# A change to a kernel

A Trainium2 kernel in raw Bass. Each change is traced through the code before it is run; then its result is given, and at the end why.

## The inputs

From the reference program:

~~~python
D_MODEL = 2048
BATCH = 1
SEQ = 256
DEPTH = 1
DEC_BATCH = 8
DEC_SEQ = 1
PAST_LEN = 2048
PAGE_SIZE = 128
NSA_HEADS = 16
NSA_KV_HEADS = 2
NSA_GROUP = NSA_HEADS // NSA_KV_HEADS
NSA_DH = 64
CMP_BLOCK = 32
CMP_STRIDE = 16
CMP_SPAN = CMP_BLOCK // CMP_STRIDE
CMP_HIDDEN = 64
SEL_BLOCK = 64
SEL_TOPK = 16
SEL_FORCE = 1.0e6
NSA_WINDOW = 512
DIL_PAIRS = ((128, 1), (512, 4), (2048, 16))
DIL_GROUPS = len(DIL_PAIRS)
DIL_HPG = 4
DIL_HEADS = DIL_GROUPS * DIL_HPG
DIL_DH = 128
ROPE_THETA = 500000.0
ROPE_FRACTION = 4
RMS_EPS = 1e-6
D_FF = ((8 * D_MODEL + 3 * 256 - 1) // (3 * 256)) * 256
Q_BLOCK = 128
NEG_INF = -1e30
NSA_Q_W = NSA_HEADS * NSA_DH
NSA_KV_W = 3 * 2 * NSA_KV_HEADS * NSA_DH
NSA_GATE_W = 3 * NSA_HEADS
DIL_QKV_W = 3 * DIL_HEADS * DIL_DH
MERGE_W = 2 * D_MODEL
PROJ_W = NSA_Q_W + NSA_KV_W + NSA_GATE_W + DIL_QKV_W + MERGE_W
DIL_OUT_W = DIL_HPG * DIL_DH
kernel_name = 'adaln_nsa_dilated_parallel_decoder_step'
~~~

The reference program's inputs, by name, type and shape:

~~~text
x_prompt: float32 [1, 256, 2048]
x_sample: float32 [8, 1, 2048]
cache_cmp_kv: float32 [1, 160, 128, 2, 2, 64]
cache_sel_kv: float32 [1, 160, 128, 2, 2, 64]
cache_win_kv: float32 [1, 8, 512, 2, 2, 64]
cache_dil1_kv: float32 [1, 8, 128, 2, 4, 128]
cache_dil2_kv: float32 [1, 8, 512, 2, 4, 128]
cache_dil3_kv: float32 [1, 8, 2048, 2, 4, 128]
page_table: int32 [8, 16]
c_prompt: float32 [1, 2048]
c_sample: float32 [8, 2048]
w_ada: float32 [1, 2048, 12288]
b_ada: float32 [1, 12288]
norm1_g: float32 [1, 2048]
w_in: float32 [1, 2048, 10544]
cmp_w1: float32 [1, 2, 32, 64, 64]
cmp_w2: float32 [1, 2, 64, 64]
cmp_pe: float32 [1, 2, 32, 64]
w_br_nsa: float32 [1, 1024, 2048]
w_br_dil: float32 [1, 512, 2048]
w_out: float32 [1, 2048, 2048]
norm2_g: float32 [1, 2048]
w_gate: float32 [1, 2048, 5632]
w_up: float32 [1, 2048, 5632]
w_down: float32 [1, 5632, 2048]
normf_g: float32 [2048]
~~~

## The kernel

This version passes the check below. Parts that the changes do not touch are left out, as marked.

~~~python
from contextlib import ExitStack
import numpy as np
import concourse.bass as bass
import concourse.mybir as mybir
from concourse.alu_op_type import AluOpType as ALU
F32 = mybir.dt.float32
F32R = mybir.dt.float32r
I32 = mybir.dt.int32
U32 = mybir.dt.uint32
ACT = mybir.ActivationFunctionType
AX = mybir.AxisListType
P = 128
# ... lines 13 to 118 left out
class Signal:
    def __init__(self, sem, seen):
        self.sem, self.seen, self.marks, self.n = sem, seen, {}, 0
    def mark(self, *key, by=1):
        self.n += by
        if key:
            assert key not in self.marks, key
            self.marks[key] = self.n
        return self.sem, by
    def at(self, *key):
        if self.seen is None:
            return self.sem, 1
        return self.sem, self.seen[key]
# ... lines 132 to 149 left out
def program(nc, i_, o_, ctx, seen):
# ... lines 151 to 158 left out
    mem = ctx.enter_context(nc.sbuf_tensor("mem", [P, WORDS], F32))
# ... lines 160 to 165 left out
    def part(words, at=None):
# ... lines 167 to 169 left out
        assert a + words <= WORDS, (a + words, WORDS)
# ... lines 171 to 211 left out
    assert top[0] == CMP0 + 2 * 16 * 64
# ... lines 213 to 215 left out
    assert top[0] == CMP0 + CMP_W
# ... lines 217 to 226 left out
    cbsh = mem[:, ctop:ctop + 508]
    chid = mem[:, ctop + 508:ctop + 1016]
    cgl = mem[:, ctop + 1016:ctop + 1524]
    kTcP = mem[:, tmV0:tmV0 + 512].rearrange("p (j n) -> p j n", j=4)
    pbsh, phid, pgl = (mem[:, tmV0 + 512 + 64 * n:tmV0 + 576 + 64 * n].rearrange("p (j n) -> p j n", j=4) for n in range(3))
    pgv = mem[:, tmV0 + 704:tmV0 + 704 + 4 * NBP]
    cmp_p = tmN[:, :, 0:2, :].rearrange("p q j f -> p q (j f)")[:, :, 0:H * NBP].rearrange("p q (x n) -> p q x n", n=NBP)
    cmp_stat = small[:, 40:72].rearrange("p (q x) -> p q x", q=QT)
    cos_at = CONST["cos_nsa"][0]
    cmp_pt = mem[:, cos_at:cos_at + 8 * P].rearrange("p (q f) -> p q f", q=QT)
    class Zone:
        def __init__(self, a, words):
            self.a, self.end = a, a + words
        def take(self, words):
            a = self.a
            self.a += words
            assert self.a <= self.end, (self.a, self.end)
            return a
    def at(a, words):
        return mem[:, a:a + words]
    z_qk, z_dqk = Zone(qk0, (G + 3) * T), Zone(dqk0, 2 * DHEADS * T)
    z_tmn, z_tmv = Zone(dqk0 + 2 * DHEADS * T, QT * 6 * P), Zone(tmV0, QT * DHEADS * P)
    z_tmp, z_const, z_at = Zone(rstd0 + T, 4 * T), Zone(CONST_A, CONST["rowsel"][0] - CONST_A), Zone(at0, 2 * EW + 4 * P)
    slot3 = z_dqk.take(4096)
    c_sample = at(z_tmv.take(CONST["before"][0] - CONST_P), CONST["before"][0] - CONST_P)
    qb = at(z_tmv.take(B * 32), B * 32).rearrange("p (b r) -> p b r", r=32)
    qz = at(z_tmv.take(DHEADS * 64), DHEADS * 64).rearrange("p (j x) -> p j x", x=64)
    dqnew = at(z_tmv.take(96), 96).rearrange("p (j b) -> p j b", b=B)
    dknew = at(z_tmv.take(96), 96).rearrange("p (j b) -> p j b", b=B)
    knew = at(z_tmv.take(16), 16).rearrange("p (j b) -> p j b", b=B)
    pcmp, ptc = at(z_tmv.take(P), P), at(z_tmv.take(P), P)
    imp = at(z_tmv.take(4 * NSEL), 4 * NSEL)
    ranks = at(z_tmv.take(4 * NSEL), 4 * NSEL).rearrange("p (j i) -> p j i", i=NSEL)
    selx = at(z_tmv.take(P), P).rearrange("p (c j) -> p c j", c=4)
    am = at(z_tmv.take(P), P).rearrange("p (c j) -> p c j", c=4)
    gx = at(z_tmv.take(192), 192)
    gate12 = at(z_tmv.take(12), 12).rearrange("p (c r) -> p c r", r=3)
    stat_m, stat_d = (at(z_tmv.take(8), 8).rearrange("p (c r) -> p c r", r=2) for n in range(2))
    stat_n = at(z_tmv.take(2), 2)
    dstat = at(z_tmv.take(8), 8)
    st_m, st_w = (at(z_tmv.take(32), 32) for n in range(2))
    first = z_dqk.a
    before_c, rk = at(z_dqk.take(NSEL * NSEL), NSEL * NSEL), at(z_dqk.take(NSEL * NSEL), NSEL * NSEL).rearrange("p (j i) -> p j i", i=NSEL)
    z_dqk2 = Zone(first, z_dqk.end - first)
    win_at = [z_dqk2.take(1024), z_qk.take(1024), z_qk.take(1024)]
    win = [at(a, 1024).rearrange("p (t f) -> p t f", t=4) for a in win_at]
    SW = 656
    S = [at(z_qk.take(SW), SW), at(z_const.take(SW), SW)]
    PTW = 4 * P + P + 2 * P
    PTs = [at(z_const.take(PTW), PTW) for n in range(2)]
    Sw = at(z_at.take(256), 256).rearrange("p (c u r h) -> p c u r h", c=4, u=2, r=2)
    oR = at(z_at.take(2048), 2048).rearrange("p (c u r f) -> p c u r f", c=4, u=2, r=2)
    st_e = at(z_const.take(P), P)
    KSB = [z_tmp.take(512) for n in range(2)] + [z_tmn.take(512) for n in range(3)] + [z_dqk2.take(512) for n in range(2)]
    kcS, vcS = (at(CMP0 + n * B * P, B * P).rearrange("p (b n) -> p b n", n=P) for n in range(2))
    Ed, PTd = S[0][:, 0:408], PTs[0][:, 0:6 * P]
    oRd = [at(KSB[2], 1024).rearrange("p (b f) -> p b f", f=P), at(KSB[0], P)]
    USES = 16
    def g_slot(w):
        return slot3 if w % 4 == 0 else ring0 + (w % 4 - 1) * SLOT
    def page(b):
        return at(g_slot(b), SLOT).rearrange("p (t f) -> p t f", f=CW)
    def dil_rows(kv, b, g):
        a = g_slot(8 + 4 * kv + b // 2) + b % 2 * 1536 + g * 512
        return at(a, 512)
    def key_buffer(y):
        return at(KSB[y % 7], 512)
    prod = mem[:, region + KT * T:region + (KT + 4) * T].rearrange("p (j t) -> p j t", t=T)
    xs8 = gT[:, 0:B].unsqueeze(1)
    mT = mem[:, region:region + KT * T].rearrange("p (j t) -> p j t", t=T)
    fT = mem[:, region:region + FT * T].rearrange("p (j t) -> p j t", t=T)
    fourth = region + FT * T
    assert fourth + SLOT <= WORDS
    spare = fourth + SLOT
    dead_consts = CONST["cos_nsa"][0]
    def tiles_at(*runs):
        return [a + j * T for a, n in runs for j in range(n)]
    ffn_high = [spare, spare + 2048, spare + 4096 + 4 * T, dead_consts]
    h_high = tiles_at((oN0, 12), (spare + 4096, 4))
    siluP = part(KT * 32).rearrange("p (k c) -> p k c", c=32)
# ... lines 307 to 316 stand in the diff
    x_high = tiles_at((region + (KT + 4) * T, 24), (spare + 4096, 4))
    x_low = tiles_at((hT0, KT), (oN0, 12))
    m_low = tiles_at((region, KT))
    KD = FT // 4
    down_high = [spare, spare + KD * P, dead_consts, dead_consts + KD * P]
    F_EARLY = 6
    f_high = tiles_at((spare + 2 * KD * P, 4), (ffn_high[2] + 2048, 2), (hT0, 16), (oN0, 12), (spare + 2 * KD * P + 4 * T, 10))
    assert f_high[3] + T <= ffn_high[1] + 2048 <= h_high[12] and f_high[-1] + T <= f_high[4] and f_high[5] + T <= WORDS
    assert dead_consts + 2 * KD * P <= CONST_P + 96
    def half_chunk(a, k, f=0, n=P):
        return piece(a, k * n, F32R)[:, :].rearrange("p (k n) -> p k n", n=n)[:, :, f * P:(f + 1) * P]
    def half_tile(a):
        return piece(a, T, F32R)[:, :]
    def slot_at(s):
        return ring0 + s * SLOT if s < 3 else fourth
    c_rows = mem[:, region:region + D]
    c_sig = facA.rearrange("p j c -> p (j c)")
    x_tm = mem[:, region + 2 * D:region + 4 * D].rearrange("p (q f) -> p q f", q=QT)
    x_ts = mem[:, region + 4 * D:region + 5 * D]
    vec_rows = mem[:, region + 5 * D:region + 5 * D + 2 * P].rearrange("p (u f) -> p u f", u=2)
    assert region + 5 * D + 512 <= fourth
    ada_row = tmp.rearrange("p j t -> p (j t)")[:, 0:512]
    y_tm, y_ts = x_tm, x_ts
    KS0 = mem[:, fourth:fourth + 4096]
    first_pages = [mem[:, a:a + 4096] for a in (hT0, region, region + 4096)]
    def first_page(b):
        return first_pages[0 if b == 0 else 1 + (b - 1) % 2]
    kv_new = mem[:, spare:spare + 2 * B * P]
    kcS0, vcS0 = (kv_new[:, n * B * P:(n + 1) * B * P].rearrange("p (b n) -> p b n", n=P) for n in range(2))
    kv_kept = nc.dram_tensor("kv_kept", (P, 2 * B * P), F32, kind="Internal").ap()
    pages = ctx.enter_context(nc.sbuf_tensor("pages", [P, B], I32))
    runs = ctx.enter_context(nc.sbuf_tensor("runs", [P, B], U32))
    bank = [ctx.enter_context(nc.psum_tensor(f"bank{n}", [P, 512], F32)) for n in range(8)]
    const_loaded = sem("const_loaded")
    pe_, act_, dve_ = signal("pe_step"), signal("act_step"), signal("dve_step")
    outs_stored = signal("outs_stored")
    stage_stored = [signal(f"stage{s}_stored") for s in range(2)]
    cmp_stored, rows_stored = signal("cmp_stored"), signal("rows_stored")
    sample_const, order_loaded = sem("sample_const"), sem("order_of_blocks_loaded")
    slot_in = [signal(f"sample_slot{s}_in") for s in range(4)]
    slot_pages = [signal(f"sample_slot{s}_pages_in") for s in range(4)]
    const_rest, c_loaded, x_loaded, vec_loaded = sem("const_rest"), sem("c_loaded"), sem("x_loaded"), sem("vec_loaded")
    pages_loaded = sem("pages_loaded")
    cmp_loaded = sem("compression_weights_loaded")
    kv_stored, kv_loaded = sem("compressed_kv_stored"), sem("compressed_kv_loaded")
    proj_in = [signal(f"projection_weights{s}_in") for s in range(4)]
    pages_in = [signal(f"pages{s}_in") for s in range(3)]
    win_in = [signal(f"window{s}_in") for s in range(3)]
    caches_copied = signal("caches_copied")
    ada_in = [signal(f"ada_weights{s}_in") for s in range(4)]
    mg_high, mg_low, mg_half = sem("merge_high_parts"), sem("merge_low_parts"), sem("merge_halves_used")
    mg_sig, mg_kept = sem("merge_sigmoids"), sem("merge_kept")
    mg_t = sem("merge_products")
    wo_high, wo_low, wo_half = sem("wout_high_parts"), sem("wout_low_parts"), sem("wout_halves_used")
    wo_t, wo_kept = sem("wout_products"), sem("wout_kept")
    ff_silu, ff_kept = sem("ffn_silu"), sem("ffn_kept")
    ff_high, ff_low, ff_half = sem("ffn_high_parts"), sem("ffn_low_parts"), sem("ffn_halves_used")
    nf_sq, nf_sum, nf_total = sem("last_norm_squares"), sem("last_norm_summed"), sem("last_norm_total")
    dn_high, dn_low, dn_half = sem("down_high_parts"), sem("down_low_parts"), sem("down_halves_used")
    dn_t, dn_kept = sem("down_products"), sem("down_kept")
    w_ld = {ph: [sem(f"{ph}_loaded{s}") for s in range(4)] for ph in ("merge", "wout", "ffn", "down")}
    w_ada, w_in, w_out = i_["w_ada"][0], i_["w_in"][0], i_["w_out"][0]
    w_gate, w_up, w_down = i_["w_gate"][0], i_["w_up"][0], i_["w_down"][0]
    w_bn, w_bd = i_["w_br_nsa"][0], i_["w_br_dil"][0]
    def rows(w, c, n=CW):
        return w[:, c].rearrange("(k p) n -> p k n", p=P)
    def head_rows(kv, c):
        return w_bn[kv * G * DH:(kv + 1) * G * DH, c].rearrange("(k d) n -> d k n", d=DH)
    CHUNKS = [(C_GATE, 48)] + [(C_KV + P * j, P) for j in range(6)] + [(P * j, P) for j in range(8)] \
        + [(C_DIL + P * j, P) for j in range(3 * DHEADS)]
    TILES = [("gate", 0)] + [(("k", "v")[j % 2], j // 2) for j in range(6)] + [("q", j) for j in range(8)] \
        + [(k, h) for k in ("dq", "dk", "dv") for h in range(DHEADS)]
    NT = len(TILES)
    def chunk_low(n):
        return ring0 + n % 4 * 2048
    def chunk_high(n):
        return ring0 + (4 + n % 2) * 2048
    def chunk_piece(a, n, dtype):
# ... lines 395 to 401 stand in the diff
    TURNED = ("k", "v", "dk", "dv")
    def made(n):
        return dve_.at("roped", n) if TILES[n][0] in ROPED else act_.at("raw", n)
    LASTN = NT - 1
    UNITS = [("d", qt, h) for h in range(HG) for qt in range(QT)] + [("n", qt, g) for g in range(G) for qt in range(QT)]
# ... lines 407 to 416 stand in the diff
        if kind == "n":
            return [((2 * kv + br) * W + kb * P, tmN[:, kb, 2 * (br + 1) + 1, kv * DH:(kv + 1) * DH])
                    for kv in range(KVH) for br in range(2) for kb in range(qt + 1)]
        return [(g * W + kb * P, tmV[:, kb, g * HG + h, :]) for g in range(NG) for kb in range(qt + 1)]
    block = ctx.enter_context(nc.Block())
    @block.sync
    def _(sp):
        sp.dma_start(c_rows[0:1, :], i_["c_prompt"]).then_inc(c_loaded, 16)
        sp.dma_start(c_rows[1:1 + B, :], i_["c_sample"]).then_inc(c_loaded, 16)
        sp.dma_start(c_all[:, 0:CONST_A], i_["const"][:, 0:CONST_A]).then_inc(const_loaded, 16)
        sp.dma_start(x_tm, i_["x_prompt"][0].rearrange("(q p) f -> p q f", p=P)).then_inc(x_loaded, 16)
        sp.dma_start(x_ts[0:B, :], i_["x_sample"].rearrange("b o f -> (b o) f")).then_inc(x_loaded, 16)
        def ada_load(a):
            part_, step = a // ADA_STEPS, a % ADA_STEPS
            sp.dma_start(slot(ada_slot(a), ADA_K, D),
                         w_ada[step * ADA_K * P:(step + 1) * ADA_K * P, part_ * D:(part_ + 1) * D].rearrange("(k p) n -> p k n", p=P))\
                .then_inc(*ada_in[ada_slot(a)].mark("w", a, by=16))
        for a in range(NA1):
            if a == 3:
                sp.dma_start(c_all[:, CONST_A:CONST_P], i_["const"][:, CONST_A:CONST_P]).then_inc(const_rest, 16)
            if a >= 3:
                sp.wait_ge(*pe_.at("ada", a - 3))
# ... lines 439 to 445 stand in the diff
            if c == 20:
                sp.wait_ge(kv_stored, 16)
                sp.wait_ge(*pe_.at("hid", "p"))
# ... lines 449 to 460 stand in the diff
                sp.dma_start(before_c, i_["const"][:, before_at:CONST_W]).then_inc(order_loaded, 16)
        for b in range(B):
            sp.wait_ge(*(dve_.at("am") if b == 0 else pe_.at("s", NU - 1) if b < 3 else pe_.at("win_used", b - 3)))
            sp.dma_start(win[b % 3], i_["cache_win_kv"][0, b].rearrange("(p t) s h d -> p t (s h d)", t=4))\
                .then_inc(*win_in[b % 3].mark("use", b, by=16))
        for w in range(B, USES):
            kv, q = (w - 8) // 4, w % 4
            sp.wait_ge(*pe_.at("used", w - 4))
            for b in (2 * q, 2 * q + 1):
                for g, (_, d) in enumerate(DIL):
                    src = i_[f"cache_dil{g + 1}_kv"][0, b].rearrange("(n r) s h d -> n r s (h d)", r=d)[:, 0, kv]
                    sp.dma_start(dil_rows(kv, b, g), src)\
                        .then_inc(*slot_in[w % 4].mark(*(("use", w) if (b % 2, g) == (1, NG - 1) else ()), by=16))
        def merge_load(s, col):
            if s < 2:
                sp.dma_start(slot(s), rows(w_in, bass.ds(col, CW))).then_inc(w_ld["merge"][s], 16)
            else:
                for kv in range(KVH):
                    sp.dma_start(slot(2)[kv * DH:(kv + 1) * DH, 0:8, :], head_rows(kv, slice(0, CW))).then_inc(w_ld["merge"][2], 16)
                sp.dma_start(slot(2)[:, 8:12, :], rows(w_bd, slice(0, CW))).then_inc(w_ld["merge"][2], 16)
        for s in range(3):
            sp.wait_ge(*pe_.at("used", 13 + s))
            merge_load(s, (C_MERGE, C_MERGE + D, 0)[s])
        with sp.Fori(1, 8) as i:
            cols = [sp.snap(i * CW + C_MERGE), sp.snap(i * CW + (C_MERGE + D))]
            sp.wait_ge(mg_half, i * 6 - 4)
            merge_load(0, cols[0])
            sp.wait_ge(mg_half, i * 6 - 2)
            merge_load(1, cols[1])
        for i in range(2):
            for s in range(4):
                if i == 0:
                    if s < 3:
                        sp.wait_ge(mg_half, 44 + 2 * s)
                else:
                    sp.wait_ge(wo_half, 2 * s + 2)
                sp.dma_start(slot(s), rows(w_out, slice((4 * i + s) * CW, (4 * i + s + 1) * CW))).then_inc(w_ld["wout"][s], 16)
        for s in range(4):
            sp.wait_ge(wo_half, 10 + 2 * s)
            sp.dma_start(slot(s), rows((w_gate, w_up)[s % 2], bass.ds((s // 2) * CW, CW))).then_inc(w_ld["ffn"][s], 16)
        with sp.Fori(1, 11) as i:
            cols = [sp.snap(i * (2 * CW)), sp.snap(i * (2 * CW) + CW)]
            for s in range(4):
                sp.wait_ge(ff_half, i * 8 + (2 * s - 6))
                sp.dma_start(slot(s), rows((w_gate, w_up)[s % 2], bass.ds(cols[s // 2], CW)))\
                    .then_inc(w_ld["ffn"][s], 16)
        def down_load(s, col):
            sp.dma_start(slot(s, KD), w_down[s * KD * P:(s + 1) * KD * P, col].rearrange("(k p) n -> p k n", p=P))\
                .then_inc(w_ld["down"][s], 16)
        for s in range(4):
            sp.wait_ge(ff_half, 80 + 2 * s + 2)
            down_load(s, bass.ds(0, CW))
        with sp.Fori(1, 8) as i:
            col = sp.snap(i * CW)
            for s in range(4):
                sp.wait_ge(dn_half, i * 8 + (2 * s - 6))
                down_load(s, bass.ds(col, CW))
        for k in range(0, KT, 4):
            sp.wait_ge(*act_.at("y", k + 2))
            sp.wait_ge(*dve_.at("y", k + 3))
            cols = slice(k * P, (k + 4) * P)
            sp.dma_start(o_["y_prompt"][0].rearrange("(q p) f -> p q f", p=P)[:, :, cols], y_tm[:, :, cols])\
                .then_inc(*outs_stored.mark(by=16))
        sp.dma_start(o_["y_sample"].rearrange("b o f -> (b o) f"), y_ts[0:B, :]).then_inc(*outs_stored.mark("y", by=16))
        sp.wait_ge(*outs_stored.at("y"))
        sp.wait_ge(*caches_copied.at("all"))
        for s in range(2):
            sp.wait_ge(*stage_stored[s].at("last"))
        sp.wait_ge(*rows_stored.at("all"))
    @block.gpsimd
    def _(pool):
        def first_gathers():
            for u in range(B):
                if u:
                    pool.wait_ge(*pe_.at(*{1: ("siluT",), 2: ("xT", KT - 1)}.get(u, ("used0", u - 2))))
                src = i_["cache_cmp_kv"][0].rearrange("n (j t) s h d -> (n j) (t s h d)", j=8)
                pool.indirect_dma_start(first_page(u), None, src, bass.IndirectOffsetOnAxis(runs[:, u:u + 1], 0))\
                    .then_inc(*pages_in[u % 3].mark("use", u, by=16))
        def selected_gathers():
            for w in range(B):
                if w == 0:
                    pool.wait_ge(*dve_.at("sample_q"))
                elif w < 4:
                    pool.wait_ge(*pe_.at("ada", NA - 4 + w))
# ... lines 545 to 558 left out
        for c in range(B // 2):
            for eighth, (z, a) in enumerate(copies("dil3", 2048, c, 8)):
                pool.wait_ge(*pe_.at("acc", 3 + (8 * c + eighth) * (NT - 4) // 32))
# ... lines 562 to 577 left out
    def _(pe):
# ... lines 579 to 609 left out
        def ada(a):
            part_, step = a // ADA_STEPS, a % ADA_STEPS
            if step == 0 and part_ not in (0, ADA_FIRST):
                pe.wait_ge(*act_.at("ada_row", part_ - 1))
            pe.wait_ge(*ada_in[ada_slot(a)].at("w", a))
            for k in range(ADA_K):
                for j in range(4):
                    last = mm(ada_banks(part_)[0][32 * j:32 * j + 32, :], siluP[:, step * ADA_K + k, :],
                              slot(ada_slot(a), ADA_K, D)[:, k, j * 512:(j + 1) * 512],
                              start=(step == k == 0), stop=(step == ADA_STEPS - 1 and k == ADA_K - 1))
            last.then_inc(*pe_.mark("ada", a))
        def ada_turn(part_):
            pe.wait_ge(*act_.at("ada_row", part_))
            if part_ not in (0, ADA_FIRST):
# ... lines 624 to 664 left out
        for x in range(NX + 2):
            if x < NA1:
                ada(x)
            sample_compress(x)
            if x and x % ADA_STEPS == 0 and x <= NA1:
                ada_turn(x // ADA_STEPS - 1)
# ... lines 671 to 691 left out
        for n in range(NT + 2):
# ... lines 693 to 712 left out
            if n < NT:
# ... lines 714 to 728 left out
                last.then_inc(*pe_.mark("acc", n))
# ... lines 730 to 741 left out
            if 1 <= n <= NT:
# ... lines 743 to 746 left out
        pe.wait_ge(*dve_.at("roped", NT - DHEADS - 1))
# ... lines 748 to 805 left out
        for u in range(NU + 2):
            if u < NU:
# ... lines 808 to 811 left out
            for a, at_unit in UNIT_OF_STEP.items():
                if at_unit == u:
                    ada(a)
# ... lines 815 to 818 left out
            if 1 <= u <= NU:
# ... lines 820 to 822 left out
            if u in TURN_AT:
                if TURN_AT[u] == ADA_FIRST + 1:
                    pe.wait_ge(*dve_.at("am"))
                    pe.wait_ge(*act_.at("cpt"))
                ada_turn(TURN_AT[u])
            if u == 14:
# ... lines 829 to 831 left out
                pe.wait_ge(*dve_.at("mod", ADA_FIRST))
# ... lines 833 to 891 left out
        def pair_values(c):
# ... lines 893 to 896 left out
            for b in (2 * c, 2 * c + 1):
                for r in range(2):
                    z = (b % 2 * 2 + r) * P
                    probs_ = PTs[c % 2][:, r * 4 * P:(4 - 3 * r) * P + r * 4 * P]
                    for t in range(4 if r == 0 else 1):
                        for g in range(4):
                            values = page(b)[:, 4 * g + t, P:2 * P] if r == 0 else win[b % 3][:, g, P:2 * P]
                            mm(bank[7][32 * g:32 * g + 32, z:z + P], probs_[:, t * P + 32 * g:t * P + 32 * g + 32], values,
# ... lines 905 to 938 left out
        pe.wait_ge(*act_.at("o", NU - 1))
        pe.wait_ge(*dve_.at("max", NU - 1))
# ... lines 941 to 1068 left out
        def ffn(i, first):
            for s in range(4):
                if first and s == 0:
                    pe.wait_ge(ff_low, 2)
                    both_halves(0)
                    continue
                if not first:
                    if s % 2:
                        pe.wait_ge(ff_kept, i * 4 + (s - 3))
                    else:
                        pe.wait_ge(ff_silu, i * 4 + (s - 2))
                for f in range(2):
                    pe.wait_ge(ff_low, i * 8 + (2 * s + f + 1))
                    split_products(bank[2 * s + f][:, 0:T], slot_at(s), ffn_high[(2 * s + f) % 4], f, KT, h_high, h_low,
                                   True, True).then_inc(ff_half, 1)
        ffn(0, True)
        with pe.Fori(1, 11) as i:
            ffn(i, False)
        def down(i, u, first, very_first=False):
            if not first:
                pe.wait_ge(dn_kept, i * 4 + (2 * u - 2))
            for s in range(4):
                for f in range(2):
                    pe.wait_ge(dn_low, i * 16 + (8 * u + 2 * s + f + 1))
                    split_products(bank[2 * u + f][:, 0:T], slot_at(s), down_high[(2 * s + f) % 4], f, KD,
                                   f_high[s * KD:(s + 1) * KD], f_low[s * KD:(s + 1) * KD], s == 0, s == 3,
                                   f"f_low{s}" if very_first and f == 0 else None).then_inc(dn_half, 1)
        pe.wait_ge(ff_silu, 42)
        down(0, 0, True, True)
        pe.wait_ge(ff_kept, 42)
        down(0, 1, True)
        with pe.Fori(1, 4) as i:
            down(i, 0, False)
            down(i, 1, False)
        pe.wait_ge(nf_sum, 16)
        mm(bank[7][:, 0:T], ones, rstd, start=True, stop=True).then_inc(nf_total, 1)
        for k in range(KT):
            pe.wait_ge(*dve_.at("yT", k))
            if k >= 8:
                pe.wait_ge(*(dve_ if k % 2 else act_).at("y", k - 8))
            z = bank[k % 8]
            for q in range(QT):
                turn(z[:, q * P:(q + 1) * P], hT[:, k, q * P:(q + 1) * P], ident)
            turn(z[0:B, TP:TP + P], hT[:, k, TP:T], ident).then_inc(*pe_.mark("y", k))
    def norm_tiles(x):
        k = 2 * (x - 2 * ADA_STEPS - 3)
        return range(k, k + 2) if 0 <= k < KT else ()
    PARTS = [(h, l) for h in range(2) for l in range(2)]
    def pair_columns(x, half, h, l):
        sh, m = 2 * (x % 4 // 2) + h, 4 * (x % 2) + 2 * half
        return KS0[l * DH:(l + 1) * DH, sh * 1024 + m * P:sh * 1024 + (m + 2) * P].rearrange("p (m n) -> p m n", n=P)
    def turned_tokens(x, half, h, l):
        return bank[4 + 2 * (x % 2) + half][h * DH:(h + 1) * DH, :].rearrange("p (m l n) -> p m l n", m=2, l=2)[:, :, l, :]
    @block.scalar
    def _(act):
        A, cp = nc.scalar.activation, nc.scalar.copy
        act.dma_start(pages[:], i_["pages"]).then_inc(pages_loaded, 16)
        act.dma_start(vec_rows[0:96, 0, :], i_["b_ada"][0].rearrange("(j f) -> j f", f=P)).then_inc(vec_loaded, 16)
        for n, v in enumerate((i_["norm1_g"][0], i_["norm2_g"][0], i_["normf_g"])):
            act.dma_start(vec_rows[KT * n:KT * (n + 1), 1, :], v.rearrange("(j f) -> j f", f=P)).then_inc(vec_loaded, 16)
        act.dma_start(cmp_all, i_["cmp_all"]).then_inc(cmp_loaded, 16)
        act.wait_ge(*pe_.at("siluT"))
        A(c_sig, bank[0][:, 0:KT * 9], ACT.Sigmoid).then_inc(*act_.mark("sig"))
        for k in range(KT + 1):
            if k < KT and k % 2 == 0:
                act.wait_ge(*pe_.at("xT", k))
                cp(xT[:, k, :], bank[2 + k % 4][:, 0:T]).then_inc(*act_.mark("xT", k))
            if k >= 1:
                act.wait_ge(*(act_ if k % 2 else dve_).at("xT", k - 1))
                if k >= 5:
                    act.wait_ge(*dve_.at("sq", k - 5))
                A(tmp[:, (k - 1) % 4, :], xT[:, k - 1, :], ACT.Square).then_inc(*act_.mark("sq", k - 1))
        def ada_out(part_):
            act.wait_ge(*pe_.at("ada", (part_ + 1) * ADA_STEPS - 1))
            if part_ >= 1:
                act.wait_ge(*pe_.at("ada_turn", part_ - 1))
            cp(ada_row, ada_banks(part_)[0][:, :]).then_inc(*act_.mark("ada_row", part_))
        act.wait_ge(*dve_.at("ms", "n1"))
        A(rstd, rstd, ACT.Sqrt).then_inc(*act_.mark("root", "n1"))
        act.wait_ge(*pe_.at("pe"))
# ... lines 1149 to 1155 stand in the diff
            cp(chunk_piece(chunk_high(n), n, F32R), chunk_piece(chunk_low(n), n, F32)).then_inc(*act_.mark("w_high", n))
        NX = 4 * B
        for x in range(NX + 3):
            if x and x % ADA_STEPS == 0 and x <= NA1:
                ada_out(x // ADA_STEPS - 1)
            for k in norm_tiles(x):
                act.wait_ge(*dve_.at("hs", "n1", k))
                A(hT[:, k, 0:TP], hT[:, k, 0:TP], ACT.Identity, bias=modT[:, k, 0:1]).then_inc(*act_.mark("h", "n1", k))
            if x < NX:
                act.wait_ge(*pe_.at("cx", x, 0))
                for h, l in PARTS:
                    cp(pair_columns(x, 0, h, l), turned_tokens(x, 0, h, l)).then_inc(*act_.mark(*(("cx", x) if (h, l) == (1, 1) else ())))
            for k in norm_tiles(x):
                act.wait_ge(*act_.at("h", "n1", k))
                cp(half_tile(n1_high[k]), hT[:, k, :]).then_inc(*act_.mark("n1_high", k))
            if x in (NX - 3, NX - 2):
                weights_high(x - NX + 3)
            if x >= 4 and x % 4 == 0:
                b = x // 4 - 1
                act.wait_ge(*pe_.at("hid", b))
                cp(cbsh[0:64].rearrange("p (j n) -> p j n", j=4)[:, :, 0:NBS],
                   bank[0][64:128, :].rearrange("p (j n) -> p j n", j=4)[:, :, 1:NBS + 1]).then_inc(*act_.mark("bsh", b))
                act.wait_ge(*dve_.at("hid", b))
                A(cgl[0:64].rearrange("p (j n) -> p j n", j=4)[:, :, 0:NBS],
                  chid[0:64].rearrange("p (j n) -> p j n", j=4)[:, :, 0:NBS], ACT.Gelu_apprx_tanh).then_inc(*act_.mark("gelu", b))
            if x >= 5 and x % 4 == 1:
                b = x // 4 - 1
                act.wait_ge(*pe_.at("kvc", b))
                cp(kcS0[:, b, 0:NBS], bank[2][:, 0:NBS]).then_inc(*act_.mark())
                cp(vcS0[0:NBS, b, :], bank[2][0:NBS, P:2 * P]).then_inc(*act_.mark("kvc", b))
        act.wait_ge(*act_.at("kvc", B - 1))
        act.dma_start(kv_kept, kv_new).then_inc(kv_stored, 16)
        def norm(tag, gate):
            if tag != "n1":
                act.wait_ge(*dve_.at("ms", tag))
                A(rstd, rstd, ACT.Sqrt).then_inc(*act_.mark("root", tag))
            if gate is None:
                return
            for k in range(KT):
                act.wait_ge(*dve_.at("hs", tag, k))
                A(hT[:, k, 0:TP], hT[:, k, 0:TP], ACT.Identity, bias=modT[:, gate * KT + k, 0:1])\
                    .then_inc(*act_.mark(*(("h", tag) if k == KT - 1 else ("h", tag, k))))
        tiles = dict(enumerate(TILES))
        stores = [0, 0]
        def tm(n):
            kind, j = TILES[n]
            if kind not in TURNED:
                return
            act.wait_ge(*pe_.at("tm", n))
            z = bank[6 + n % 2]
            zq = z[:, 0:TP].rearrange("p (q f) -> p q f", q=QT)
            if kind in "kv":
                dst, row = tmN[:, :, 2 * j + (kind == "v"), :], 2 * j + (kind == "v")
            elif kind == "dv":
                dst, row = tmV[:, :, j, :], 6 + DHEADS + j
            else:
                u = (j // 2) % 2
                if j >= 4 and j % 2 == 0:
                    act.wait_ge(*stage_stored[u].last())
                dst, row = stage[:, u, :, (j % 2) * P:(j % 2 + 1) * P], 6 + j
            cp(dst, zq).then_inc(*act_.mark())
            cp(tmS[0:B, row, :], z[0:B, TP:TP + P]).then_inc(*act_.mark("tm", n))
            if kind == "dk" and j % 2:
                u, g, hh = (j // 2) % 2, j // HG, (j % HG) - 1
                act.wait_ge(*act_.last())
                o = o_[f"p_dil{g + 1}"][0, 0]
                if g == 0:
                    act.dma_start(o[:, 0, hh:hh + 2, :].rearrange("t h d -> t (h d)"), stage[:, u, 1, :])\
                        .then_inc(*stage_stored[u].mark(by=16))
                else:
                    act.dma_start(o[:, 0, hh:hh + 2, :].rearrange("(q p) h d -> p q (h d)", p=P), stage[:, u, :, :])\
                        .then_inc(*stage_stored[u].mark(*(("last",) if j >= DHEADS - 4 else ()), by=16))
            if kind == "v":
                act.wait_ge(*act_.last())
                name = ("cmp", "sel", "win")[j]
                act.dma_start(o_["p_" + name][0, 0].rearrange("(q p) s h d -> p q (s h d)", p=P),
                              tmN[:, :, 2 * j:2 * j + 2, :].rearrange("p q j f -> p q (j f)"))\
                    .then_inc(*(cmp_stored.mark("p_cmp", by=16) if j == 0 else rows_stored.mark(by=16)))
                dst = o_["s_" + name][0, :, 0] if j < 2 else o_["s_win"][0, :, WIN - 1]
                act.dma_start(dst.rearrange("b s h d -> b (s h d)"),
# ... lines 1236 to 1252 left out
        for n in range(NT + 2):
            if n < NT:
                act.wait_ge(*pe_.at("acc", n))
                if n + 2 < NT:
# ... lines 1257 to 1290 left out
        for n in range(NT):
# ... lines 1292 to 1307 left out
        for u in range(NU + 2):
            if u - 1 in PART_END:
                ada_out(PART_END[u - 1])
            if u < NU:
# ... lines 1312 to 1326 left out
            if 1 <= u <= NU:
# ... lines 1328 to 1369 left out
        act.wait_ge(*pe_.at("pv", NU - 1))
# ... lines 1371 to 1515 left out
    def _(dve):
# ... lines 1517 to 1577 left out
        for x in range(NX + 3):
            if x > 2 and x % ADA_STEPS == 2 and x <= NA1 + 2:
                ada_mod(x // ADA_STEPS - 1)
            if x == 2 * ADA_STEPS + 2:
# ... lines 1582 to 1630 left out
        for n in range(NT):
            kind, j = TILES[n]
            if n + 2 < NT:
# ... lines 1634 to 1686 left out
        dve.wait_ge(*pe_.at("acc", NT - 1))
# ... lines 1688 to 1744 left out
                link(v.tensor_tensor(rk[0:H], rk[0:H], const("before")[0:H].rearrange("p (j i) -> p j i", i=NSEL), ALU.mult))
# ... lines 1746 to 1782 left out
        for u in range(NU):
# ... lines 1784 to 1826 left out
            if u - 1 in TURN_AT:
                ada_mod(TURN_AT[u - 1])
# ... lines 1829 to 1867 left out
        dve.wait_ge(*pe_.at("pv", NU - 1))
# ... lines 1869 to 2061 left out
        def down(i, u, before, kept_before=True, very_first=False):
# ... lines 2063 to 2108 left out
~~~

## The check

Each version is built for the chip and then run in the instruction-level simulator with its race detector on. The run must end, and the outputs must be finite and agree with the reference within bounds. A version can fail by a data race, a semaphore race, a deadlock, NaN or inf, wrong values, a read of memory that it has not written, or a refusal by the build. The simulator fills memory that was never written with NaN and refuses most reads of bytes that still belong to an earlier tile. The race detector takes semaphore waits and drains, with what follows from them, as order. Queue order serves between TensorE's matmuls and transposes, except in the row-tile case below; on another engine it does not order a compute instruction's write after an earlier compute instruction's read, whatever the distance. It also counts as data races, when nothing orders them, two engines on one PSUM bank and 32-partition quadrant, reads included; two matmuls from different row tiles of one tiling mode into one bank and quadrant; and two Pool instructions in which different Q7 cores both read or both write the same 16 partitions, the cores being counted from each operand's start partition. A wait on an engine's compute instruction covers its earlier compute instructions. Most reads of SBUF or PSUM bytes last written under another tensor's name are refused, padding included.

## Change 1, to the kernel above

~~~diff
--- before.py
+++ after.py
@@ -307,10 +307,10 @@
     ADA_PARTS, ADA_K = 6, 2
     ADA_STEPS = KT // ADA_K
     NA = ADA_PARTS * ADA_STEPS
-    ADA_FIRST = 3
+    ADA_FIRST = 4
     NA1 = ADA_FIRST * ADA_STEPS
     def ada_slot(a):
-        return a % 3 if a < NA1 else (a - NA1) % 3
+        return a % 3 if a < NA1 else (a - NA1 + 2) % 3
     def ada_banks(part_):
         return (bank[3], bank[1]) if part_ < ADA_FIRST else (bank[6], bank[7])
     merge_high, wout_high = ffn_high[0:3], ffn_high[3:] + ffn_high[0:3]
@@ -395,7 +395,7 @@
         w = CHUNKS[n][1]
         return piece(a, KT * w, dtype)[:, :].rearrange("p (k n) -> p k n", n=w)
     def acc_bank(n):
-        return (1, 3, 0, 2)[n % 4]
+        return (1, 3, 0, 2)[n % 4] if n else 7
     n1_high = tiles_at((oN0, 12), (at0 + 1024 + 2 * T, 3), (rstd0, 1))
     n1_low = tiles_at((hT0, KT))
     ROPED = ("k", "q", "dq", "dk")
@@ -407,10 +407,10 @@
     ND = HG * QT
     NU = len(UNITS)
     NF = NA - NA1
-    UNIT_OF_STEP = {NA1 + i: i if i < 2 else i - 1 for i in range(NF)}
+    UNIT_OF_STEP = {NA1 + i: i * (NU - 2) // (NF - 1) for i in range(NF)}
     PART_END = {UNIT_OF_STEP[(p + 1) * ADA_STEPS - 1]: p for p in range(ADA_FIRST, ADA_PARTS)}
-    TURN_AT = {10: ADA_FIRST, 21: ADA_FIRST + 1, NU + 1: ADA_FIRST + 2}
-    assert max(UNIT_OF_STEP.values()) == NU - 2 and NF == 3 * ADA_STEPS
+    TURN_AT = {12: ADA_FIRST, NU + 1: ADA_FIRST + 1}
+    assert NF == 2 * ADA_STEPS and max(PART_END) == NU - 2 and min(PART_END) <= 10
     def blocks(u):
         kind, qt, h = UNITS[u]
         W = P * (qt + 1)
@@ -439,7 +439,7 @@
             ada_load(a)
         for c, (col, n) in enumerate(CHUNKS):
             if c < 4:
-                sp.wait_ge(*pe_.at("ada", NA1 - 3 if c < 2 else NA1 - 2))
+                sp.wait_ge(*pe_.at("ada", NA1 - 2 if c < 2 else NA1 - 1))
             else:
                 sp.wait_ge(*pe_.at("acc", c - 4))
             sp.dma_start(chunk_piece(chunk_low(c), c, F32), rows(w_in, slice(col, col + n))).then_inc(*proj_in[c % 4].mark("proj", c, by=16))
@@ -449,12 +449,12 @@
                 sp.dma_start(kcS.rearrange("p b n -> p (b n)"), kv_kept[:, 0:B * P]).then_inc(kv_loaded, 16)
                 sp.dma_start(vcS.rearrange("p b f -> p (b f)"), kv_kept[:, B * P:2 * B * P]).then_inc(kv_loaded, 16)
         for a in range(NA1, NA1 + 3):
-            sp.wait_ge(*pe_.at("acc", NT - 2 if a == NA1 else NT - 1))
+            sp.wait_ge(*pe_.at("acc", NT - 2 if a == NA1 + 1 else NT - 1))
             ada_load(a)
         for a in range(NA1 + 3, NA):
             sp.wait_ge(*pe_.at("ada", a - 3))
             ada_load(a)
-            if a == NA1 + 12:
+            if a == NA1 + 9:
                 sp.wait_ge(*dve_.at("sample_q"))
                 before_at = CONST["before"][0]
                 sp.dma_start(c_sample, i_["const"][:, CONST_P:before_at]).then_inc(sample_const, 16)
@@ -1149,7 +1149,7 @@
         cp(peb[0:64, :], bank[1][0:64, 0:2]).then_inc(*act_.mark("peb"))
         def weights_high(n):
             if n < 2:
-                act.wait_ge(*pe_.at("ada", NA1 - 1))
+                act.wait_ge(*pe_.at("ada", NA1 - 3))
             act.wait_ge(*proj_in[n % 4].at("proj", n))
             if n >= 2:
                 act.wait_ge(*pe_.at("acc", n - 2))
~~~

### Trace

1. Hunks in order.
- Constants: `ADA_FIRST` 3→4. `KT // ADA_K` is 16/2, so `ADA_STEPS` = 8 and `NA` = 48. `NA1` goes 24→32. `ada_slot` for later steps becomes `(a - NA1 + 2) % 3`.
- `acc_bank(0)` moves from bank 1 to bank 7.
- `UNIT_OF_STEP` and `TURN_AT` change: 16 late steps instead of 24, and two late turns.
- SP: the ada waits before chunks 0 to 3 become NA1-2 and NA1-1.
- SP: the `acc` wait before the first late loads, and the late step (NA1+9) that carries the sample constants.
- ACT: `weights_high` waits for `ada` NA1-3.

2. Ring slots at the first seam. Early steps use `a % 3`: step 29 slot 2, 30 slot 0, 31 slot 1. Late steps: 32 gives 2, 33 gives 0, 34 gives 1. The rotation is unbroken, so `pe_.at("ada", a - 3)` still names the slot's previous reader. A slot holds 2·2048 = 4096 words. `chunk_low` puts chunks 0 and 1 in slot 0 and chunks 2 and 3 in slot 1. `chunk_high` uses slot 2. Slot 0 is last read by step 30 = NA1-2, slot 1 by 31 = NA1-1, slot 2 by 29 = NA1-3. The three new waits match exactly.

3. The second seam. CHUNKS counts 1+6+8+36 = 51 = NT. Chunk 50 has 50%4 = 2, slot 1; chunks 48 and 49 are in slot 0; the high copies are in slot 2. Step 32 (slot 2) waits `acc` 50. Step 33 (slot 0) waits `acc` 49. Step 34 (slot 1) waits `acc` 50. All are sufficient.

4. Third seam, the gathers. `selected_gathers` waits `ada` 45, 46, 47 for w = 1, 2, 3, which use slots 0, 1, 2. New slots: (45-30)%3 = 0, then 1, then 2. They agree.

5. Do all early parts get turned? NX = 32. PE runs x to 33: `ada(x)` for 0 to 31, turns at 8, 16, 24, 32. ACT runs to 34 with `ada_out` at 8, 16, 24, 32. DVE runs to 34 with `ada_mod` at 10, 18, 26, 34. Part 3 fits on the very last DVE trip, and `ada_out(3)` waits `ada_turn` 2 from x = 24.

6. Can the overlap of ada steps and weight splitting deadlock? ACT at x = 29 enters `weights_high(0)` and needs `proj` 0, whose load waits `ada` 30. PE reaches `ada(30)` at the head of x = 30, after `sample_compress(29)`. ACT has already issued its `cx` 29 copies, and gelu 6 was issued at x = 28. Step 30's weights need only `ada` 27. So PE needs nothing that ACT issues after that wait, as far as printed lines show. At x = 30, `weights_high(1)` again needs only `ada` 30, via SP. The bodies of `sample_compress` and of the DVE counterpart are left out; no printed line forms a cycle.

7. Banks 1 and 3. `ada_turn(3)` writes bank 1 at PE x = 32 and DVE reads it at x = 34. With the old mapping, chunk 0's accumulation would write bank 1 soon after; bank 7 avoids that. Chunk 1 takes bank 3, last read by ACT's `cp(ada_row, ...)`. `ada_turn(3)` begins with `pe.wait_ge(*act_.at("ada_row", part_))`, so that read is ordered. Bank 1 returns at chunk 4. Its exact waits are left out. A wait there on a low weight part produced by DVE in its projection loop would cover `ada_mod(3)`, which is earlier on DVE.

8. Bank 7 for chunk 0. Its earlier user is `turned_tokens(31, 1, ...)`, read by the engine that makes the copies; those copies are consumed by the compression matmuls before the projection, so PE should have waited for them. Its next user is the turned tile 1 at `bank[6 + n % 2]`. `made(1)` is DVE's `roped` 1, following ACT's raw copy of tile 1, which comes after raw 0 on ACT. If PE's turn waits `made(1)`, as that helper is meant for, the gate read is covered. The ada turns into bank 7 come much later.

9. `ada_row` is in `tmp`. The part 3 copy at x = 32 sits after the norm tiles (x = 19 to 26). PE reads it before `acc` 0, and ACT's later work in the projection loop waits `acc`. The seam holds there.

10. Unit schedule. NU = 8 + 16 = 24, so the unit is i·22//15: 0,1,2,4,5,7,8,10 for part 4 and 11,13,14,16,17,19,20,22 for part 5. `PART_END` is {10: 4, 22: 5}; the assert holds (NF = 16, max 22, min 10). ACT runs `ada_out(4)` at u = 11. PE's step 40 at u = 11 waits `ada_row` 4; ACT reaches it after its u = 10 work. Earlier the part ended at 6 and the next began at 7, the same one-unit spacing, so ACT's preceding trip asks PE for the same relative units.

11. Turns. Part 4 turns at PE u = 12, after ACT's u = 11. DVE's `ada_mod(4)` runs at u = 13. PE at u = 14 waits `dve_.at("mod", ADA_FIRST)` = mod 4 before its other use of bank 7. DVE's u = 13 trip would have to need something PE issues after that wait for a hang; nothing printed does. Part 5 turns at u = 25, the last trip of `range(NU + 2)`. The branch `TURN_AT[u] == ADA_FIRST + 1` is now this turn, so `am` and `cpt` still guard bank 7 after the u = 14 work. PE formerly waited for both at u = 21, so their producers cannot depend on later PE work. `ada_turn(5)` also waits mod 4.

12. Does the sample constant load still come late enough? `before_c` lies over the dilated q and k buffers, read by scores of units 0 to 7. At a = NA1+9 = 41, SP has waited `ada` 38, i = 6, unit 132//15 = 8. Formerly a = 36 waited `ada` 33, i = 9, unit 8. Within a unit, `ada` follows the scores, so the scores through 8 are issued and complete in order. The point on PE is identical, which also keeps `c_sample` against the value tiles as it was.

13. The last modulation. DVE's loop stops at u = 23, so `ada_mod(5)` for `TURN_AT` 25 is in left-out lines. Should it be spelled through `ADA_FIRST + 2`, it would name part 6; that line is not visible and cannot be charged.

14. Weighing. Slot rotation, seam waits, turn counts and the load at unit 8 all agree numerically. The riskiest new access is chunk 0 in bank 7 together with part 3's turn in bank 1; `return (1, 3, 0, 2)[n % 4] if n else 7` separates chunk 0 from DVE's late read, and the `ada_row` wait closes bank 3. Residual risk is a hidden bank 7 or part-number use, or a hidden wait around x = 29. The forecast is a pass.

Verdict before the run: it passes the check (chance of passing: 79 in 100).

### Result

The version passed the check. It also gave the right result on a Trainium2 chip.

## Why change 1 passed

A near version failed with a data race:

~~~text
RaceCondition: Single-core race (core 0)
WRITE(mem) without proper synchronization with prior op WRITE(piece0_57) that updates ada_weights0_in to 272, but this WRITE only waited on ada_weights0_in >= 256. Both are SDMA packets (numbered per (queue, engine) ring, over the whole run, in the order their producers registered them): prior is packets on HWDGE queue of SP (qSPDynamicHW) engines 0,1,2,3,4,5,6,7,8,9,10,11,12,13,14,15 (#108 on engine 0); current is packets on SWDGE queue 0 (qPoolDynamic) engines 0,1,2,3,4,5,6,7,8,9,10,11,12,13,14,15 (#41 on engine 0): different DMA queues, and nothing but a waited semaphore orders packets acro [cut]
[cut]
~~~

From that version to this one:

~~~diff
--- before.py
+++ after.py
@@ -311,5 +311,5 @@
     NA1 = ADA_FIRST * ADA_STEPS
     def ada_slot(a):
-        return a % 3 if a < NA1 else (a - NA1) % 3
+        return a % 3 if a < NA1 else (a - NA1 + 2) % 3
     def ada_banks(part_):
         return (bank[3], bank[1]) if part_ < ADA_FIRST else (bank[6], bank[7])
@@ -450,5 +450,5 @@
                 sp.dma_start(vcS.rearrange("p b f -> p (b f)"), kv_kept[:, B * P:2 * B * P]).then_inc(kv_loaded, 16)
         for a in range(NA1, NA1 + 3):
-            sp.wait_ge(*pe_.at("acc", NT - 2 if a == NA1 else NT - 1))
+            sp.wait_ge(*pe_.at("acc", NT - 2 if a == NA1 + 1 else NT - 1))
             ada_load(a)
         for a in range(NA1 + 3, NA):
~~~

The easiest place to break is the hand-over of the weight ring from the last modulation steps to the page gathers. The gathers wait `pe_.at("ada", NA - 4 + w)`, so with `NA` = 48, w = 1, 2, 3 wait for steps 45, 46, 47. They write `ring0 + (w % 4 - 1) * SLOT`, slots 0, 1, 2. With `(a - NA1 + 2) % 3` and `NA1` = 32, those steps read slots 0, 1, 2, so each gather follows its slot's last load and last read.

The near version used `(a - NA1) % 3`: steps 45, 46, 47 took slots 1, 2, 0. Slot 0 then had 11 early loads and 6 late ones. The 17th, for step 47, brings its semaphore to 17·16 = 272. The gather w = 1 knew only that step 45 was done, after step 44's load at 256. That matches the message: a prior SP write reaching 272 in `ada_weights0_in`, and an SWDGE write that waited only on 256. Naming it gather w = 1 is likely, from the code.

The old kernel had 24 late steps, a multiple of 3, so the plain rotation ended on slots 0, 1, 2.

The trace in hindsight. The forecast was right. Step 4 decided it: it matched steps 45, 46, 47 to slots 0, 1, 2 against the gathers' waits, the place where the near version raced. Steps 2 and 3 close the other two seams, and their numbers recount correctly. Step 14 ranked the bank 7 and bank 1 accesses as riskiest, ahead of the gather hand-over. Steps 6, 7, 8, 11, 12 and 13 lean partly on left-out lines. The pass settles their doubts for the simulator: no deadlock near x = 29, no bank conflict, no wrong part number in the last modulation. The chip run gave the right result.

To carry over. When the number of steps sharing a rotating buffer changes, recompute which slot each of the last steps uses, and compare it with the hard-coded step that every later writer of that slot waits for.
